# A change to a kernel

A Trainium2 kernel in raw Bass. Each change is traced through the code before it is run; then its result is given, and at the end why.

## The inputs

From the reference program:

~~~python
D_MODEL = 1024
BATCH = 1
SEQ = 128
DEPTH = 2
DEC_BATCH = 1
DEC_SEQ = 512
PAST_LEN = 128
GRID_W = 64
F_GROUPS = 4
F_GROUP_DIM = 64
F_WIDTH = F_GROUPS * F_GROUP_DIM
MLA_HEADS = 8
QK_NOPE = 64
QK_ROPE = 32
V_DIM = 64
Q_LORA = 256
KV_LORA = 128
MLA_WIDTH = MLA_HEADS * V_DIM
GLA_HEADS = 4
GLA_DK = 32
GLA_DV = 64
GLA_WIDTH = GLA_HEADS * GLA_DV
GLA_GATE_RANK = 16
GLA_TAU = 16.0
GLA_CHUNK = 64
D_FF = 4 * D_MODEL
N_BRANCH = 3
ROPE_BASE = 10000.0
NORM_EPS = 1e-6
Q_BLOCK = 128
IN_SIZES = (F_WIDTH, Q_LORA, KV_LORA, QK_ROPE, GLA_HEADS * GLA_DK, GLA_HEADS * GLA_DK,
            GLA_WIDTH, GLA_WIDTH, GLA_GATE_RANK, GLA_GATE_RANK, N_BRANCH * D_MODEL)
D_IN = F_WIDTH + Q_LORA + KV_LORA + QK_ROPE + 2 * GLA_HEADS * GLA_DK + 2 * GLA_WIDTH + 2 * GLA_GATE_RANK + N_BRANCH * D_MODEL
kernel_name = 'hybrid_fourier_mla_gla_prefix_dit_step'
~~~

The reference program's inputs, by name, type and shape:

~~~text
x_prompt: float32 [1, 128, 1024]
x_sample: float32 [1, 512, 1024]
c: float32 [1, 1024]
cache_mla_ckv: float32 [1, 2, 128, 128]
cache_mla_krope: float32 [1, 2, 128, 32]
state_gla: float32 [1, 2, 2, 4, 32, 64]
c_ctx: float32 [1024]
w_mod: float32 [2, 1024, 6144]
b_mod: float32 [2, 6144]
norm1_g: float32 [2, 1024]
w_in: float32 [2, 1024, 4544]
mla_q_norm_g: float32 [2, 256]
mla_kv_norm_g: float32 [2, 128]
w_q_up: float32 [2, 256, 768]
w_kv_up: float32 [2, 128, 1024]
gla_wa2_f: float32 [2, 16, 128]
gla_ba_f: float32 [2, 128]
gla_wa2_b: float32 [2, 16, 128]
gla_ba_b: float32 [2, 128]
gla_norm_g: float32 [2, 256]
w_o_fourier: float32 [2, 256, 1024]
w_o_mla: float32 [2, 512, 1024]
w_o_gla: float32 [2, 256, 1024]
w_out: float32 [2, 1024, 1024]
norm2_g: float32 [2, 1024]
w_ff1: float32 [2, 1024, 4096]
w_ff2: float32 [2, 4096, 1024]
final_norm_g: float32 [1024]
~~~

## The kernel

This version passes the check below. Parts that the changes do not touch are left out, as marked.

~~~python
from contextlib import ExitStack
import numpy as np
import concourse.bass as bass
from concourse import mybir
ALU = mybir.AluOpType
ACT = mybir.ActivationFunctionType
AX = mybir.AxisListType
F32 = mybir.dt.float32
F32R = mybir.dt.float32r
U8 = mybir.dt.uint8
P = 128
D = 1024
KT = D // P
DEPTH = 2
CTX = 128
LAT = 512
TOK = CTX + LAT
HALF = TOK // 2
# ... lines 19 to 30 left out
G_HEADS = 4
G_DK = 32
G_DV = 64
CH = 128
NCH = TOK // CH
LEVELS = [64, 32, 16, 8, 4, 2, 1, 0]
TAU = 16.0
PER = 12 + 4 * KT + KT + 4 * 2 * KT
GATE0 = 12
MIX0 = GATE0 + KT
# ... lines 41 to 46 left out
LAG = 2
PAIRS = FRONT_TILES + 5 * KT + OUT_TILES + FF_BLOCKS * 2 * KT
# ... lines 49 to 56 stand in the diff
START_PAIRS = 2 * UNIT_PAIRS
def mods_after(s):
    l, i = divmod(s, PER)
# ... lines 60 to 68 left out
MOD_FROM = [START_PAIRS + sum(mods_after(t) for t in range(s)) for s in range(MAIN + 1)]
assert MOD_FROM[MAIN] == MOD_PAIRS
# ... lines 71 to 87 left out
def product_of(s):
    l, i = divmod(s, PER)
    if i < MIX0:
        n = i + 1
    elif i < OUT0:
        m, q = divmod(i - MIX0, 3)
# ... lines 94 to 97 left out
def halves_in(lo, up):
    return range(lo // KT, up // KT)
# ... lines 100 to 119 left out
C_DC = C_B64 + P
C_DS = C_DC + P
# ... lines 122 to 129 left out
U_PQ = U_ZFTOK + NCH * F_W
# ... lines 131 to 140 left out
U_T = U_QK + 2 * 2 * TOK
U_KT = U_T + G_HEADS * TOK
# ... lines 143 to 151 stand in the diff
class Engine:
    def __init__(self, eng, per_layer, step=None):
        self.eng, self.per_layer, self.step = eng, per_layer, step
        self.n, self.layer = 0, 0
    def at(self, sem, n):
        per, start = self.per_layer[id(sem)]
        return self.layer * per + n + start
# ... lines 159 to 162 left out
def build(nc, xT, cond, stream, small, vecs, table, dft, mask, yT, ckvT_out, krT_out, st_out, x_kept):
    per_layer = {}
    at = [-(-nc.sbuf_base // 32) * 32]
# ... lines 166 to 169 left out
    with ExitStack() as ctx:
# ... lines 171 to 173 left out
        U = nc.alloc_sbuf_tensor_at("scratch", [P, U_N], F32, offset=at[0])
        uh = sb("hid_hi_parts", [P, KT, TOK], F32R)
        ul = sb("hid_lo_parts", [P, KT, TOK], F32R)
        M = sb("merged", [P, KT, TOK])
# ... lines 178 to 183 left out
        msk = sb("level_masks", [P, len(LEVELS), P], U8, 1)
# ... lines 185 to 193 left out
        FB = sb("gate_prefix_sums", [P, 2, NCH, CH + 1])
# ... lines 195 to 198 left out
        assert at[0] <= nc.sbuf_usable_end, at[0] - nc.sbuf_usable_end
        ps = ctx.enter_context(nc.psum_tensor("ps", [P, 8, 512], F32))
        def sem(name, per=0, start=0):
            s = ctx.enter_context(nc.semaphore(name))
            per_layer[id(s)] = (per, start)
            return s
# ... lines 205 to 235 left out
        gate_mm = sem("gate_mm", 2 * KT)
        gate_sb = sem("gate_sb", 2 * KT)
        gate_used = sem("gate_used", KT)
        x_back = [sem(f"x_back{k}", 16) for k in range(KT)]
        x_out = [sem(f"x_out{k}") for k in range(KT)]
# ... lines 241 to 243 left out
        f_cat = sem("f_cat", 1)
# ... lines 245 to 248 left out
        v_dve = sem("v_dve", 4)
        kq_mm = sem("kq_mm", 20)
        k_sb = sem("k_sb", 8)
        qn_sb = sem("qn_sb", 4)
        qc_sb = sem("qc_sb", 4)
        q_rope = sem("q_rope", 4)
        s_mm = sem("s_mm", BLOCKS)
        negmax = sem("negmax", 2 * BLOCKS)
        exp_done = sem("exp_done", 2 * BLOCKS)
        p_ready = sem("p_ready", 2 * BLOCKS)
        pt_mm = sem("pt_mm", 2 * BLOCKS)
        pt_sb = sem("pt_sb", 2 * BLOCKS)
        pv_mm = sem("pv_mm", BLOCKS)
        o_cat = sem("o_cat", BLOCKS)
# ... lines 263 to 269 left out
        states_ready = sem("states_ready", 1)
        e_diff = sem("e_diff", 7)
# ... lines 272 to 278 stand in the diff
        og_sb = sem("og_sb", 1)
        og_ms = sem("og_ms", 1)
# ... lines 281 to 317 left out
        PQ = U[:, U_PQ:U_PQ + 4 * TOK].rearrange("p (a n) -> p a n", a=4)
        mask_f = U[:, U_PQ:U_PQ + 8 * CH]
# ... lines 320 to 329 left out
        Ts = U[:, U_T:U_T + G_HEADS * TOK].rearrange("p (h n) -> p h n", h=G_HEADS)
# ... lines 331 to 338 left out
        def tab(c, n=P, rows=slice(0, P)):
            return cst[rows, c:c + n]
# ... lines 341 to 376 left out
        def _(pool):
# ... lines 378 to 384 left out
            for e.layer in range(DEPTH):
# ... lines 386 to 392 left out
                pool.dma_start(ckvT_out[e.layer], ckvT[:, 0:CTX]).then_inc(ckv_out, 16)
                pool.dma_start(krT_out[e.layer], misc[0:32, 0:CTX]).then_inc(ckv_out, 16)
                pool.wait_ge(states_ready, e.at(states_ready, 1))
                pool.dma_start(st_out[e.layer], states[:, :, 0, :]).then_inc(state_out, 16)
                pool.wait_ge(og_mm, e.at(og_mm, 1))
                if e.layer + 1 < DEPTH:
                    pool.dma_start(sm[:, :], small[e.layer + 1]).then_inc(small_in, 16)
# ... lines 400 to 403 left out
                if e.layer + 1 < DEPTH:
                    for k in range(KT):
                        pool.wait_ge(pair_free[k % 2], e.at(pair_free[k % 2], (PAIRS - KT + k) // 2 + 1))
                        pool.dma_start(x_kept[:, k, :], x[:, k, :]).then_inc(x_out[k], 16)
# ... lines 408 to 410 left out
        def _(pe):
            e = Engine(pe, per_layer)
            mm = nc.tensor.matmul
# ... lines 414 to 420 left out
            def tile_ready(i):
                pe.wait_ge(w_ready, e.layer * PER + i + 1)
# ... lines 423 to 427 left out
            def two_products(o, i, hi, lo, ready, at0):
                for k in range(KT + LAG):
# ... lines 430 to 435 left out
                    if k >= LAG:
# ... lines 437 to 439 left out
                        k_step(o + 1, e.layer * PER + i + 1, k - LAG, hi, lo, k == LAG, k == KT + LAG - 1)
            def mod_pair(n):
                u, j = divmod(n, UNIT_PAIRS)
# ... lines 443 to 447 left out
                for i in range(2):
                    at_ = PLACE["mod", 2 * n + i]
                    for c in range(2):
                        cols = 32 * (2 * i + c)
                        last = mm(ps[cols:cols + 32, unit_bank(u), :], cs[:, 2 * j + i, :],
# ... lines 453 to 455 left out
            def turn_unit(u):
                pe.wait_ge(mod_row, u + 1)
                for j in range(4):
                    last = mm(ps[:, unit_bank(u), 4 * j:4 * j + 4], mrow[:, j * P:(j + 1) * P],
                              tab(C_SEL, 4), start=True, stop=True)
                last.then_inc(mod_turned, 1)
            def modulation(i):
                s = e.layer * PER + i
# ... lines 464 to 467 left out
            def mean_square(n):
                pe.wait_ge(sums, e.at(sums, n))
                for h in range(2):
                    mm(ps[:, 4 + h, 0:HALF], tab(C_ONE), M[:, 0, h * HALF:(h + 1) * HALF], start=True, stop=False)
                pe.wait_ge(x_squared, e.at(x_squared, KT * n))
                for h in range(2):
                    last = mm(ps[:, 4 + h, 0:HALF], tab(C_ONE), M[:, KT - 1, h * HALF:(h + 1) * HALF],
                              start=False, stop=True)
                last.then_inc(meansq, 1)
            def bubble(i, n):
                s = e.layer * PER + i
# ... lines 479 to 487 left out
            def gates(n):
                for g in range(gate_step[0], gate_step[0] + n):
                    t, h, k = g // (2 * KT), g // KT % 2, g % KT
                    s = e.layer * PER + GATE0 + t
# ... lines 492 to 501 stand in the diff
                        if h == 1:
                            pe.sem_inc(mm_done, 1)
                gate_step[0] = (gate_step[0] + n) % (2 * KT * KT)
            def turn(out, src, rows=P):
                return nc.tensor.transpose(out, src, tab(C_ID))
# ... lines 507 to 515 left out
            for e.layer in range(DEPTH):
# ... lines 517 to 519 left out
                for q in range(2, FRONT_TILES):
# ... lines 521 to 524 left out
                    if q == 4:
                        pe.wait_ge(mod_read, 2 if e.layer == 0 else 9)
                        pe.wait_ge(lora_sq, e.at(lora_sq, 1))
                        for h in range(2):
                            cols = slice(h * HALF, (h + 1) * HALF)
                            for t in range(2):
                                mm(ps[:, 4 + h, 0:HALF], tab(C_ONE), M[:, t, cols], start=(t == 0), stop=(t == 1))
                            last = mm(ps[:, 6 + h, 0:HALF], tab(C_O128), M[:, 5, cols], start=True, stop=True)
                        last.then_inc(lora_ms, 1)
                    if q == 6:
                        pe.wait_ge(lora_rstd, e.at(lora_rstd, 1))
                        pe.wait_ge(small_in, e.at(small_in, 16))
                        for h in range(2):
                            for d in range(2):
                                rows = slice(32 + 64 * d, 64 + 64 * d)
                                last = mm(ps[:, 4 + 2 * d + h, 0:HALF], sm[rows, SM_WA:SM_WA + P],
                                          misc[rows, h * HALF:(h + 1) * HALF], start=True, stop=True)
                        last.then_inc(la_mm, 1)
                    if q == 8:
                        pe.wait_ge(la_u_ready, e.at(la_u_ready, 2))
                        for c in range(NCH):
                            for t in range(2):
                                last = turn(ps[:, 4 + c // 2, (c % 2) * 256 + t * P:(c % 2) * 256 + (t + 1) * P],
                                            zfT[:, t, c * CH:(c + 1) * CH])
                        last.then_inc(zf_turned, 1)
                    if q == 10:
                        pe.wait_ge(zf_tok_ready, e.at(zf_tok_ready, 1))
                        for c in range(NCH):
                            for t in range(2):
                                last = turn(ps[:, 4 + c // 2, (c % 2) * 256 + t * P:(c % 2) * 256 + (t + 1) * P],
                                            gvT[:, t, c * CH:(c + 1) * CH])
                        last.then_inc(gv_turned, 1)
                pe.wait_ge(dft_in, e.at(dft_in, 16))
                for a in range(2):
                    pe.wait_ge(pair_free[a], e.at(pair_free[a], FRONT_TILES // 2))
                    for t in range(2):
                        for c in range(4):
                            last = mm(ps[:, 2 * a + t, :], zf_tok[:, c + 1, t * P:(t + 1) * P], DFT[:, a, c, :],
# ... lines 563 to 565 left out
                for a in range(2):
                    for t in range(2):
# ... lines 568 to 581 stand in the diff
                pe.wait_ge(lora_ready, e.at(lora_ready, 1))
                def query_key_part(p, j):
                    bank = 7 if p else FIRST_BANK[j]
                    if p == 0:
# ... lines 586 to 591 stand in the diff
                    elif j == 3:
                        pe.wait_ge(qn_sb, e.at(qn_sb, p + 1))
                    elif j == 4:
                        pe.wait_ge(q_rope, e.at(q_rope, p + 1))
                    if j < 2:
                        last = mm(ps[:, bank, 0:KEYS // 2], sm[:, SM_WK + p * P:SM_WK + (p + 1) * P],
                                  ckvT[:, j * KEYS // 2:(j + 1) * KEYS // 2], start=True, stop=True)
                    else:
                        for r in ((j - 2,) if j < 4 else (0, 1)):
                            out = ps[:, bank, 0:LAT] if j < 4 else ps[:, bank, r * CTX:(r + 1) * CTX]
                            for t in range(2):
                                w = SM_WQ + ((2 * p + r) * 2 + t) * P
                                last = mm(out, sm[:, w:w + P], cq[:, t, CTX:TOK] if j < 4 else cq[:, t, 0:CTX],
                                          start=(t == 0), stop=(t == 1))
                    last.then_inc(kq_mm, 1)
                def value_tokens(c):
                    mm(ps[:, V_BANK[c], :], ckvT[:, c * P:(c + 1) * P], sm[:, SM_WV:SM_WV + HEADS * V_DIM],
                       start=True, stop=True).then_inc(v_mm, 1)
                def scores(u):
                    p, i = divmod(u, 5)
                    b = p % 2
                    if i == 0:
                        pe.wait_ge(k_sb, e.at(k_sb, 2 * p + 2))
# ... lines 615 to 618 left out
                    spans = ((0, CTX),) if i == 0 else ((CTX, CTX + HALF), (CTX + HALF, KEYS))
                    for j, (lo, up) in enumerate(spans):
                        for a in range(2):
                            rows = slice(64 * a, 64 * a + 64)
                            mm(ps[:, 2 * a + j, 0:up - lo], qn[rows, b, i * P:(i + 1) * P], kn[rows, b, lo:up],
                               start=True, stop=False)
                    for j, (lo, up) in enumerate(spans):
                        for a in range(2):
                            rows = slice(64 * b + 32 * a, 64 * b + 32 * a + 32)
                            last = mm(ps[:, 2 * a + j, 0:up - lo], qr[rows, i * P:(i + 1) * P], kr[rows, lo:up],
                                      start=False, stop=True)
                    last.then_inc(s_mm, 1)
                def turn_probs(n):
                    u, a = divmod(n, 2)
# ... lines 633 to 636 left out
                        last = turn(ps[:, 4 + c // 3, (c % 3) * P:(c % 3 + 1) * P], pb[:, n % 3, c * P:(c + 1) * P])
                    last.then_inc(pt_mm, 1)
# ... lines 639 to 645 stand in the diff
                        for a in range(2):
                            h = 2 * p + a
                            last = mm(ps[64 * a:64 * a + 64, 6, 0:P], v_tok[:, c, h * V_DIM:(h + 1) * V_DIM],
# ... lines 649 to 665 stand in the diff
                for u in range(BLOCKS + 1):
                    if u >= 1:
                        turn_probs(2 * u - 2)
                    if u < BLOCKS:
                        scores(u)
                    if u >= 1:
                        turn_probs(2 * u - 1)
                    if u < BLOCKS and u // 5 + 1 < HEADS // 2:
                        query_key_part(u // 5 + 1, u % 5)
# ... lines 675 to 688 stand in the diff
                    for j, c in enumerate(chunks):
                        last = mm(ps[:, U_BANK[2 * d + j // 2], (j % 2) * 256:(j % 2 + 1) * 256], KTt[:, d, j, :],
# ... lines 691 to 693 left out
                for lv in range(8):
                    pe.wait_ge(level_ready, e.at(level_ready, lv + 1))
                    if lv == 1:
                        pe.wait_ge(first_sb, e.at(first_sb, 1))
                    elif lv > 1:
                        pe.wait_ge(score_sb, e.at(score_sb, lv - 1))
                    for j in range(NCH):
# ... lines 701 to 713 stand in the diff
                pe.wait_ge(score_sb, e.at(score_sb, 7))
                pe.wait_ge(states_ready, e.at(states_ready, 1))
                for t in range(2):
                    for c in range(NCH):
                        out = ps[:, t, (c - 1) * CH:c * CH] if c else ps[:, 2, t * CH:(t + 1) * CH]
                        for h in (2 * t, 2 * t + 1):
                            r = 64 * (h % 2)
                            last = mm(out[r:r + 64, :], gvt[:, c, h * G_DV:(h + 1) * G_DV],
                                      Ts[:, h, c * CH:(c + 1) * CH], start=True, stop=True)
                        for d, slot in ((0, c - 1), (1, 4 - c)) if c else ():
                            w = states[:, d, slot, t * P:(t + 1) * P] if slot else \
                                sm[:, SM_ST + d * 256 + t * P:SM_ST + d * 256 + (t + 1) * P]
                            last = mm(out, w, QD[:, d, c * CH:(c + 1) * CH], start=False, stop=True,
# ... lines 727 to 729 left out
                pe.wait_ge(gate_sb, e.at(gate_sb, 2 * KT))
                for t in range(2):
                    for h in range(2):
                        last = mm(ps[:, 4 + 2 * t + h, 0:HALF], tab(C_B64), OSQ[:, t, h * HALF:(h + 1) * HALF],
# ... lines 734 to 780 left out
        def _(act):
            e = Engine(act, per_layer, act_step)
            fn = nc.scalar.activation
            copy = nc.scalar.copy
            def split_hi(s):
# ... lines 786 to 791 left out
                for n in range(2):
                    ks = slice(4 * n, 4 * n + 4)
                    copy(wh[:, s % SPLIT, ks, :], raw[:, t % RAW, ks, :]).then_inc(w_hi, 1)
            def split_next(i):
                split_hi(e.layer * PER + i + SPLIT)
            def unit_row(u):
# ... lines 798 to 800 left out
                copy(mrow, ps[:, unit_bank(u), :]).then_inc(mod_row, 1)
# ... lines 802 to 809 left out
            def norm_factor(n):
                act.wait_ge(meansq, e.at(meansq, n))
                rsqrt(halves(R), ps[:, 4:6, 0:HALF], e.link).then_inc(rstd, 1)
            def norm(n):
                act.wait_ge(mod_read, 6 * e.layer + (2 if n == 0 else 5))
                shift = modv[:, 3 * n * KT:(3 * n + 1) * KT, :]
                for k in range(KT):
# ... lines 817 to 821 left out
                    copy(hh[:, k, :], M[:, k, :]).then_inc(h_hi, 1)
# ... lines 823 to 834 left out
            for e.layer in range(DEPTH):
                norm(0)
                for q in range(FRONT_TILES):
# ... lines 838 to 856 left out
                    if q == 6:
                        act.wait_ge(lora_ready, e.at(lora_ready, 1))
                        act.wait_ge(la_mm, e.at(la_mm, 1))
                        for d in range(2):
                            fn(halves(la_e[d]), ps[:, 4 + 2 * d:6 + 2 * d, 0:HALF], ACT.Abs, bias=vl(e.layer, V_BA + d))
                            fn(halves(la_u[d]), ps[:, 4 + 2 * d:6 + 2 * d, 0:HALF], ACT.Identity,
                               bias=vl(e.layer, V_BA + d)).then_inc(la_u_ready, 1)
# ... lines 864 to 873 left out
                copy(ckvT[:, TOK:KEYS], sm[:, SM_CKV:SM_CKV + CTX])
                act.wait_ge(dft_mm, e.at(dft_mm, 4))
                for g in range(4):
                    copy(kr[32 * g:32 * g + 32, 0:CTX], misc[0:32, 0:CTX])
                copy(kr[:, TOK:KEYS], sm[:, SM_KR:SM_KR + CTX]).then_inc(keys_copied, 1)
                for a in range(2):
                    ins = copy(PQ[:, a, CTX:TOK], ps[:, a, :])
                ins.then_inc(pq_act, 1)
                def query_key_part(p, j):
                    b = p % 2
                    if j == 3:
                        return
                    act.wait_ge(kq_mm, e.at(kq_mm, 5 * p + j + 1))
                    bank = 7 if p else FIRST_BANK[j]
                    if j < 2:
                        copy(kn[:, b, j * KEYS // 2:(j + 1) * KEYS // 2], ps[:, bank, 0:KEYS // 2]).then_inc(k_sb, 1)
                    elif j == 2:
                        copy(qn[:, b, CTX:TOK], ps[:, bank, :]).then_inc(qn_sb, 1)
                    else:
                        copy(qn[:, b, 0:CTX], ps[:, bank, 0:CTX])
                        copy(qr[64 * b:64 * b + 64, 0:CTX], ps[0:64, bank, CTX:2 * CTX]).then_inc(qc_sb, 1)
                def exponent(n):
# ... lines 896 to 900 left out
                    src = ps[:, b:b + 2, 0:HALF] if i else ps[:, b:b + 1, 0:CTX]
# ... lines 902 to 904 left out
                def probs_turned(n):
                    u, a = divmod(n, 2)
# ... lines 907 to 909 left out
                    if u % 5:
                        copy(pT[:, a, 0:3 * P], ps[:, 4, 0:3 * P])
                        ins = copy(pT[:, a, 3 * P:5 * P], ps[:, 5, 0:2 * P])
# ... lines 913 to 924 stand in the diff
                        probs_turned(2 * u - 1)
                    if u < BLOCKS:
                        exponent(2 * u)
# ... lines 928 to 942 stand in the diff
                act.wait_ge(gd_diff, e.at(gd_diff, 1))
                fn(KD[:, 0, :], KD[:, 0, :], ACT.Exp, scale=1 / TAU)
                fn(KD[:, 1, :].rearrange("p (c n) -> p c n", c=NCH), FB[:, 1, :, 0:CH], ACT.Exp, scale=1 / TAU).then_inc(gd_exp, 1)
                act.wait_ge(gd_diff, e.at(gd_diff, 2))
# ... lines 947 to 965 stand in the diff
                act.wait_ge(state_out, e.at(state_out, 16))
                act.wait_ge(og_mm, e.at(og_mm, 1))
# ... lines 968 to 973 left out
                rsqrt(OR.rearrange("p t (h n) -> p (t h) n", h=2), ps[:, 4:8, 0:HALF], e.link).then_inc(og_rstd, 1)
                for k in range(6, KT):
                    act.wait_ge(og_cat, e.at(og_cat, k - 5))
                    copy(uh[:, k, :], M[:, k, :]).then_inc(cat_hi, 1)
                for m in range(KT):
                    i, o = MIX0 + 3 * m, O_MIX + 5 * m
                    act.wait_ge(gate_scratch_free, e.at(gate_scratch_free, 1 + m))
                    if m == 0:
                        act.wait_ge(gate_sb, e.at(gate_sb, 2 * KT))
                    fn(G[:, 0, :], x[:, m, :], ACT.Sigmoid).then_inc(gate_used, 1)
                    for q in range(2):
                        act.wait_ge(mm_done, e.at(mm_done, done(o + q)))
                        fn(halves(G[:, 1 + q, :]), pair(o + q), ACT.Sigmoid).then_inc(pair_free[(o + q) % 2], 1)
                        split_next(i + q)
                        modulation(i + q)
                    split_next(i + 2)
# ... lines 990 to 992 left out
                for k in range(KT):
                    copy(hh[:, k, :], M[:, k, :]).then_inc(m_hi, 1)
                for q in range(OUT_TILES):
                    if q < OUT_TILES - 1:
                        split_next(OUT0 + q)
# ... lines 998 to 1000 left out
                split_next(OUT0 + OUT_TILES - 1)
# ... lines 1002 to 1005 left out
                for f in range(FF_BLOCKS):
                    i, o = FF0 + 2 * KT * f, O_FF + 2 * KT * f
                    for q in range(KT):
# ... lines 1009 to 1011 left out
                        copy(uh[:, q, :], hid[:, q % 2, :]).then_inc(hid_hi, 1)
                        split_next(i + q)
# ... lines 1014 to 1028 left out
        def _(dve):
            e = Engine(dve, per_layer, dve_step)
            v = nc.vector
            tt, ts, stt, cp = v.tensor_tensor, v.tensor_scalar, v.scalar_tensor_tensor, v.tensor_copy
# ... lines 1033 to 1043 left out
            def split_next(i):
                split_lo(e.layer * PER + i + SPLIT)
# ... lines 1046 to 1103 left out
            for e.layer in range(DEPTH):
                if e.layer == 0:
# ... lines 1106 to 1109 left out
                for q in range(FRONT_TILES):
                    split_next(q)
                    modulation(q)
                    if q == 4:
                        dve.wait_ge(lora_rstd, e.at(lora_rstd, 1))
                        e.link(ts(M[:, 6, :], M[:, 6, :], ATT_SCALE, None, ALU.mult))
                        for t in range(2):
                            stt(cq[:, t, :], cq[:, t, :], vl(e.layer, V_QG + t), M[:, 6, :], ALU.mult, ALU.mult)
                        stt(ckvT[:, 0:TOK], ckvT[:, 0:TOK], vl(e.layer, V_KVG), M[:, 7, :], ALU.mult, ALU.mult).then_inc(lora_ready, 1)
                    if q == 7:
# ... lines 1120 to 1123 left out
                        for d in range(2):
                            for c in range(NCH):
                                ins = v.tensor_tensor_scan(FB[:, d, c, 1:CH + 1], la_u[d][:, c * CH:(c + 1) * CH],
                                                           zero.to_broadcast([P, CH]), 0.0, ALU.add, ALU.min)
                        ins.then_inc(prefix_ready, 1)
                    if q == 8:
                        dve.wait_ge(zf_turned, e.at(zf_turned, 1))
                        for b in range(3):
                            ins = cp(zf_tok[:, 2 * b:min(2 * b + 2, NCH), :].rearrange("p c n -> p (c n)"),
                                     ps[:, 4 + b, 0:512 if b < 2 else 256])
                        ins.then_inc(zf_tok_ready, 1)
                    if q == 10:
                        dve.wait_ge(gv_turned, e.at(gv_turned, 1))
                        for b in range(3):
                            ins = cp(gvt[:, 2 * b:min(2 * b + 2, NCH), :].rearrange("p c n -> p (c n)"),
# ... lines 1139 to 1144 left out
                tt(rt[0:32, 0, :], misc[0:32, CTX:TOK], tab(C_COS, LAT, slice(0, 32)), ALU.mult)
                e.link(tt(rt[0:32, 1, :], misc[64:96, CTX:TOK], tab(C_COS, LAT, slice(64, 96)), ALU.mult))
                for a in range(2, 4):
                    cp(PQ[:, a, CTX:TOK], ps[:, a, :])
                dve.wait_ge(f_cols, e.at(f_cols, 1))
                cp(PQ[:, :, 0:CTX], ps[:, 4, :].rearrange("p (a n) -> p a n", a=4)).then_inc(pq_dve, 1)
                for g in range(4):
                    ins = tt(kr[32 * g:32 * g + 32, CTX:TOK], rt[0:32, 0, :], rt[0:32, 1, :], ALU.add)
# ... lines 1153 to 1160 stand in the diff
                def rope(p):
                    b = p % 2
                    dve.wait_ge(kq_mm, e.at(kq_mm, 5 * p + 4))
                    bank = 7 if p else FIRST_BANK[3]
                    tt(rt[0:64, 0, :], ps[0:64, bank, :], tab(C_COS, LAT, slice(0, 64)), ALU.mult)
                    e.link(tt(rt[0:64, 1, :], ps[64:128, bank, :], tab(C_COS, LAT, slice(64, 128)), ALU.mult))
                    tt(qr[64 * b:64 * b + 64, CTX:TOK], rt[0:64, 0, :], rt[0:64, 1, :], ALU.add).then_inc(q_rope, 1)
                def maximum(n):
                    i = n // 2 % 5
                    b = 2 * (n % 2)
                    src = ps[:, b:b + 2, 0:HALF] if i else ps[:, b:b + 1, 0:CTX]
# ... lines 1172 to 1175 left out
                    p = pb[:, n % 3, 0:TOK if n // 2 % 5 else CTX]
                    ts(p, p, stat[:, 2, n % 4:n % 4 + 1], None, ALU.mult).then_inc(p_ready, 1)
# ... lines 1178 to 1185 stand in the diff
                        dve.wait_ge(s_mm, e.at(s_mm, u + 1))
                        maximum(2 * u)
# ... lines 1188 to 1190 left out
                    if u >= 1:
                        p, i = divmod(u - 1, 5)
                        dve.wait_ge(pv_mm, e.at(pv_mm, u))
                        cp(M[:, 2 + p, i * P:(i + 1) * P], ps[:, 6, 0:P]).then_inc(o_cat, 1)
                    if u % 5 == 3 and u // 5 + 1 < HEADS // 2:
                        rope(u // 5 + 1)
                for d, dst, lo_ in ((0, KD[:, 0, :], 1), (1, QD[:, 1, :], 0)):
                    tt(dst.rearrange("p (c n) -> p c n", c=NCH),
                             FB[:, d, :, CH:CH + 1].to_broadcast([P, NCH, CH]), FB[:, d, :, lo_:lo_ + CH], ALU.subtract).then_inc(gd_diff, 1)
                dve.wait_ge(gd_exp, e.at(gd_exp, 1))
                tt(KD, KD, gqk[:, 1:2, :].to_broadcast([P, 2, TOK]), ALU.mult).then_inc(gd_ready, 1)
                dve.wait_ge(gd_exp, e.at(gd_exp, 2))
                tt(QD, QD, gqk[:, 0:1, :].to_broadcast([P, 2, TOK]), ALU.mult)
                dve.wait_ge(kt_mm, e.at(kt_mm, 1))
                for d in range(2):
                    ins = cp(KTt[:, d, :, :].rearrange("p c n -> p (c n)"), ps[:, 4 + d, :])
                ins.then_inc(kt_sb, 1)
                def differences(lv):
                    s, b = LEVELS[lv], lv % 2
                    if lv >= 2:
                        dve.wait_ge(level_ready, e.at(level_ready, lv - 1))
# ... lines 1212 to 1214 left out
                    tt(level(E[:, b], 1, s, 1), prefix(1, s, 1, 0), middle(1, s), ALU.subtract).then_inc(e_diff, 1)
                differences(0)
# ... lines 1217 to 1222 stand in the diff
                    for j in range(4):
                        slot = j if d == 0 or j == 0 else 4 - j
                        u = ps[:, U_BANK[2 * d + j // 2], (j % 2) * 256:(j % 2 + 1) * 256]
# ... lines 1226 to 1228 left out
                for slot in (1, 2, 3):
# ... lines 1230 to 1232 left out
                        ins = stt(states[:, d, slot, :], old, gdec[:, d, c:c + 1], states[:, d, slot, :],
                                  ALU.mult, ALU.add)
# ... lines 1235 to 1245 stand in the diff
                    if lv < 8:
                        if lv >= 2:
                            dve.wait_ge(score_mm, e.at(score_mm, lv - 1))
                        if lv < 7:
                            dve.wait_ge(e_exp, e.at(e_exp, lv + 1))
                            ins = tt(QKl[:, lv % 2, :, :], E[:, lv % 2, :, :], gqk[:, :, :], ALU.mult)
                        else:
                            ins = stt(QKl[:, lv % 2, 0, :], gqk[:, 0, :], 2.0 * D, gqk[:, 1, :], ALU.mult, ALU.mult)
                        ins.then_inc(level_ready, 1)
                    if lv >= 2:
                        dve.wait_ge(score_mm, e.at(score_mm, lv))
                        if lv == 2:
                            dve.wait_ge(first_sb, e.at(first_sb, 1))
                        for h in range(G_HEADS):
# ... lines 1260 to 1269 stand in the diff
                    low(ul[:, k, :], M[:, k, :], uh[:, k, :]).then_inc(cat_ready, 1)
                dve.wait_ge(og_rstd, e.at(og_rstd, 1))
                for t in range(2):
                    e.link(stt(M[:, 6 + t, :], OT[:, t, :], vl(e.layer, V_GG + t), OR[:, t, :], ALU.mult, ALU.mult))
# ... lines 1274 to 1280 left out
                for m in range(KT):
                    i, o = MIX0 + 3 * m, O_MIX + 5 * m
                    for q in range(2):
                        split_next(i + q)
# ... lines 1285 to 1301 left out
                    split_next(i + 2)
# ... lines 1303 to 1307 left out
                dve.wait_ge(mod_read, 6 * e.layer + 3)
                for q in range(OUT_TILES):
# ... lines 1310 to 1314 left out
                    split_next(OUT0 + q)
                    modulation(OUT0 + q)
                norm(1)
                dve.wait_ge(mod_read, 6 * e.layer + 5)
                square_of[0] = 1
                for f in range(FF_BLOCKS):
# ... lines 1321 to 1328 left out
                    for q in range(KT):
                        if f == 0 and q == 0:
                            dve.wait_ge(mod_read, 6 * e.layer + 6)
# ... lines 1332 to 1445 left out
~~~

## The check

Each version is built for the chip and then run in the instruction-level simulator with its race detector on. The run must end, and the outputs must be finite and agree with the reference within bounds. A version can fail by a data race, a semaphore race, a deadlock, NaN or inf, wrong values, a read of memory that it has not written, or a refusal by the build. The simulator fills memory that was never written with NaN and refuses most reads of bytes that still belong to an earlier tile.

## Change 1, to the kernel above

~~~diff
--- before.py
+++ after.py
@@ -49,8 +49,10 @@
 O_MIX = FRONT_TILES
 O_OUT = O_MIX + 5 * KT
 O_FF = O_OUT + OUT_TILES
-GATE_PREP, GATE_LEVEL = 32, 12
-assert GATE_PREP + 8 * GATE_LEVEL == 2 * KT * KT
+GATE_GLUE, GATE_PREP, GATE_LEVEL = (5, 5, 6), (16, 8), 11
+G_PREP = sum(GATE_GLUE)
+G_LEVELS = G_PREP + sum(GATE_PREP)
+assert G_LEVELS + 8 * GATE_LEVEL == 2 * KT * KT
 UNITS = 6 * DEPTH
 UNIT_PAIRS = KT // 2
 MOD_PAIRS = UNITS * UNIT_PAIRS
@@ -143,9 +145,9 @@
 U_QD = U_KT + 8 * P
 U_N = 2 * KT * TOK
 BLOCKS = 5 * HEADS // 2
-V_BANK = (0, 1, 2, 3, 0, 1)
-FIRST_BANK = (7, 4, 5, 6, 7)
-U_BANK = (6, 0, 1, 2)
+V_BANK = (4, 5, 4, 5, 0, 1)
+FIRST_BANK = (3, 0, 1, 2, 3)
+U_BANK = (0, 1, 2, 3)
 assert U_RT + 2 * LAT <= U_N and U_QD + 2 * TOK <= U_N and U_ZFT + 2 * TOK <= U_N
 LN = "natural_log"
 EXP = "exp_and_others"
@@ -272,7 +274,7 @@
         e_exp = sem("e_exp", 7)
         level_ready = sem("level_ready", 8)
         score_mm = sem("score_mm", 8)
-        ctx_score = sem("ctx_score", 8)
+        ctx_score = sem("ctx_score", 16)
         first_sb = sem("first_sb", 1)
         score_sb = sem("score_sb", 7)
         og_mm = sem("og_mm", 1)
@@ -492,10 +494,10 @@
                     if k == 0:
                         if h == 0:
                             tile_ready(GATE0 + t)
-                        if g > 0:
-                            pe.wait_ge(gate_sb, e.at(gate_sb, g // KT))
+                        if g >= 2 * KT:
+                            pe.wait_ge(gate_sb, e.at(gate_sb, g // KT - 1))
                     for j, (w, a) in enumerate(((wh, hh), (wh, hl), (wl, hh))):
-                        last = mm(ps[:, 7, 0:HALF], w[:, s % 2, k, :], a[:, k, h * HALF:(h + 1) * HALF],
+                        last = mm(ps[:, 7 - h, 0:HALF], w[:, s % 2, k, :], a[:, k, h * HALF:(h + 1) * HALF],
                                   start=(k == 0 and j == 0), stop=(k == KT - 1 and j == 2))
                     if k == KT - 1:
                         last.then_inc(gate_mm, 1)
@@ -568,14 +570,15 @@
                         last = mm(ps[:, 4, (2 * a + t) * P:(2 * a + t + 1) * P], zf_tok[:, 0, t * P:(t + 1) * P],
                                   tab(C_XC + a * P), start=True, stop=True)
                 last.then_inc(f_cols, 1)
+                gates(GATE_GLUE[0])
                 pe.wait_ge(pq_act, e.at(pq_act, 1))
                 pe.wait_ge(pq_dve, e.at(pq_dve, 1))
                 for t in range(2):
                     for a in range(2):
-                        mm(ps[:, 5 + t, :], tab(C_DC + a * P), PQ[:, 2 * a + t, CTX:TOK], start=(a == 0), stop=(a == 1))
+                        mm(ps[:, t, :], tab(C_DC + a * P), PQ[:, 2 * a + t, CTX:TOK], start=(a == 0), stop=(a == 1))
                 for t in range(2):
                     for a in range(2):
-                        last = mm(ps[:, 4, t * P:(t + 1) * P], tab(C_DC + a * P), PQ[:, 2 * a + t, 0:CTX],
+                        last = mm(ps[:, 2, t * P:(t + 1) * P], tab(C_DC + a * P), PQ[:, 2 * a + t, 0:CTX],
                                   start=(a == 0), stop=(a == 1))
                 last.then_inc(f_mm, 1)
                 pe.wait_ge(keys_copied, e.at(keys_copied, 1))
@@ -586,6 +589,8 @@
                         if j == 4:
                             pe.wait_ge(k_sb, e.at(k_sb, 1))
                     elif j == 0:
+                        if p == 1:
+                            pe.wait_ge(gate_sb, e.at(gate_sb, 1))
                         pe.wait_ge(qc_sb, e.at(qc_sb, p))
                     elif j == 1 or j == 2:
                         pe.wait_ge(k_sb, e.at(k_sb, 2 * p + j))
@@ -639,7 +644,9 @@
                 def values(u):
                     p, i = divmod(u, 5)
                     pe.wait_ge(pt_sb, e.at(pt_sb, 2 * u + 2))
-                    if u >= 1:
+                    if u == 0:
+                        pe.wait_ge(gate_sb, e.at(gate_sb, 2))
+                    else:
                         pe.wait_ge(o_cat, e.at(o_cat, u))
                     chunks = range(1, 6) if i else (0,)
                     for j, c in enumerate(chunks):
@@ -649,17 +656,22 @@
                                       pT[:, a, j * P:(j + 1) * P], start=(j == 0), stop=(c == chunks[-1]))
                     last.then_inc(pv_mm, 1)
                 query_key_part(0, 0)
-                for c in range(4):
-                    value_tokens(c)
+                value_tokens(0)
+                value_tokens(1)
                 pe.wait_ge(f_cat, e.at(f_cat, 1))
-                query_key_part(0, 1)
-                query_key_part(0, 2)
-                query_key_part(0, 3)
+                for j in range(1, 4):
+                    query_key_part(0, j)
+                gates(GATE_GLUE[1])
                 pe.wait_ge(v_dve, e.at(v_dve, 1))
+                value_tokens(2)
+                pe.wait_ge(v_dve, e.at(v_dve, 2))
+                value_tokens(3)
+                query_key_part(0, 4)
+                pe.wait_ge(k_sb, e.at(k_sb, 2))
                 value_tokens(4)
-                query_key_part(0, 4)
-                pe.wait_ge(v_dve, e.at(v_dve, 2))
+                pe.wait_ge(qn_sb, e.at(qn_sb, 1))
                 value_tokens(5)
+                gates(GATE_GLUE[2])
                 pe.wait_ge(kr_ready, e.at(kr_ready, 1))
                 pe.wait_ge(v_dve, e.at(v_dve, 4))
                 pe.wait_ge(v_act, e.at(v_act, 2))
@@ -675,14 +687,16 @@
                     if u >= 1:
                         values(u - 1)
                 pe.wait_ge(qc_sb, e.at(qc_sb, HEADS // 2))
-                gates(GATE_PREP - KT)
+                gates(GATE_PREP[0] // 2)
+                pe.wait_ge(o_cat, e.at(o_cat, BLOCKS))
+                gates(GATE_PREP[0] // 2)
                 pe.wait_ge(gd_ready, e.at(gd_ready, 1))
                 pe.wait_ge(pt_sb, e.at(pt_sb, 2 * BLOCKS))
                 for d, chunks in enumerate(((0, 1, 2, 3), (0, 2, 3, 4))):
                     for j, c in enumerate(chunks):
                         last = turn(ps[:, 4 + d, j * P:(j + 1) * P], KD[:, d, c * CH:(c + 1) * CH])
                 last.then_inc(kt_mm, 1)
-                gates(KT)
+                gates(GATE_PREP[1])
                 pe.wait_ge(kt_sb, e.at(kt_sb, 1))
                 pe.wait_ge(o_cat, e.at(o_cat, BLOCKS))
                 for d, chunks in enumerate(((0, 1, 2, 3), (0, 2, 3, 4))):
@@ -701,13 +715,13 @@
                         for h in range(G_HEADS):
                             c = (j - h) % NCH
                             rows = slice(32 * h, 32 * h + 32)
-                            out = ps[:, h, (c - 1) * CH:c * CH] if c else ps[:, 4 + h % 3, h // 3 * CH:(h // 3 + 1) * CH]
-                            if h == 3 and c == 0:
-                                pe.wait_ge(ctx_score, e.at(ctx_score, lv + 1))
+                            out = ps[:, h, (c - 1) * CH:c * CH] if c else ps[:, 4 + h % 2, h // 2 * CH:(h // 2 + 1) * CH]
+                            if h >= 2 and c == 0:
+                                pe.wait_ge(ctx_score, e.at(ctx_score, 2 * lv + h - 1))
                             cols = slice(c * CH, (c + 1) * CH)
                             w = QKl[rows, lv % 2, 1, cols] if lv < 7 else tab(C_ONE, P, rows)
                             last = mm(out, w, QKl[rows, lv % 2, 0, cols], start=True, stop=True)
-                            if h == 0 and c == 0:
+                            if h < 2 and c == 0:
                                 last.then_inc(ctx_score, 1)
                     last.then_inc(score_mm, 1)
                     gates(GATE_LEVEL)
@@ -913,12 +927,23 @@
                     else:
                         ins = copy(pT[:, a, 0:P], ps[:, 4, 0:P])
                     ins.then_inc(pt_sb, 1)
-                query_key_part(0, 0)
+                def gate_halves(lo, up):
+                    for j in halves_in(lo, up):
+                        t, h = divmod(j, 2)
+                        act.wait_ge(gate_mm, e.at(gate_mm, j + 1))
+                        if e.layer > 0 and h == 0:
+                            act.wait_ge(x_out[t], 16)
+                        copy(x[:, t, h * HALF:(h + 1) * HALF], ps[:, 7 - h, 0:HALF]).then_inc(gate_sb, 1)
+                        if h == 1:
+                            split_next(GATE0 + t)
+                for j in range(3):
+                    query_key_part(0, j)
+                gate_halves(0, sum(GATE_GLUE[:2]))
                 for c in (2, 3):
                     act.wait_ge(v_mm, e.at(v_mm, c + 1))
                     copy(v_tok[:, c, :], ps[:, V_BANK[c], :]).then_inc(v_act, 1)
-                for j in (1, 2, 4):
-                    query_key_part(0, j)
+                query_key_part(0, 4)
+                gate_halves(sum(GATE_GLUE[:2]), G_PREP)
                 for u in range(BLOCKS + 1):
                     if u >= 1:
                         probs_turned(2 * u - 2)
@@ -928,15 +953,6 @@
                         exponent(2 * u + 1)
                         if u // 5 + 1 < HEADS // 2:
                             query_key_part(u // 5 + 1, u % 5)
-                def gate_halves(lo, up):
-                    for j in halves_in(lo, up):
-                        t, h = divmod(j, 2)
-                        act.wait_ge(gate_mm, e.at(gate_mm, j + 1))
-                        if e.layer > 0 and h == 0:
-                            act.wait_ge(x_out[t], 16)
-                        copy(x[:, t, h * HALF:(h + 1) * HALF], ps[:, 7, 0:HALF]).then_inc(gate_sb, 1)
-                        if h == 1:
-                            split_next(GATE0 + t)
                 def decays(lv):
                     act.wait_ge(e_diff, e.at(e_diff, lv + 1))
                     fn(E[:, lv % 2, :, :], E[:, lv % 2, :, :], ACT.Exp, scale=1 / TAU).then_inc(e_exp, 1)
@@ -947,19 +963,20 @@
                 fn(QD[:, 0, :].rearrange("p (c n) -> p c n", c=NCH), FB[:, 0, :, 1:CH + 1], ACT.Exp, scale=1 / TAU)
                 fn(QD[:, 1, :], QD[:, 1, :], ACT.Exp, scale=1 / TAU)
                 fn(gdec[:, :, :], FB[:, :, :, CH], ACT.Exp, scale=1 / TAU).then_inc(gd_exp, 1)
-                gate_halves(0, GATE_PREP - KT)
+                gate_halves(G_PREP, G_PREP + GATE_PREP[0])
                 decays(0)
                 decays(1)
-                gate_halves(GATE_PREP - KT, GATE_PREP)
+                gate_halves(G_PREP + GATE_PREP[0], G_LEVELS)
                 act.wait_ge(score_mm, e.at(score_mm, 1))
                 for h in range(G_HEADS):
                     copy(Ts[:, h, CTX:TOK], ps[:, h, :])
-                copy(Ts[:, 0:3, 0:CTX], ps[:, 4:7, 0:CH])
-                copy(Ts[:, 3, 0:CTX], ps[:, 4, CH:2 * CH]).then_inc(first_sb, 1)
+                for h in range(2):
+                    ins = copy(Ts[:, h::2, 0:CTX], ps[:, 4 + h, 0:2 * CH].rearrange("p (t n) -> p t n", t=2))
+                ins.then_inc(first_sb, 1)
                 for lv in range(1, 9):
                     if lv < 6:
                         decays(lv + 1)
-                    gate_halves(GATE_PREP + GATE_LEVEL * (lv - 1), GATE_PREP + GATE_LEVEL * lv)
+                    gate_halves(G_LEVELS + GATE_LEVEL * (lv - 1), G_LEVELS + GATE_LEVEL * lv)
                 act.wait_ge(score_mm, e.at(score_mm, 8))
                 for k in range(6):
                     copy(uh[:, k, :], M[:, k, :]).then_inc(cat_hi, 1)
@@ -1153,8 +1170,8 @@
                 ins.then_inc(kr_ready, 1)
                 dve.wait_ge(f_mm, e.at(f_mm, 1))
                 for t in range(2):
-                    cp(M[:, t, CTX:TOK], ps[:, 5 + t, :])
-                cp(M[:, 0:2, 0:CTX], ps[:, 4, 0:2 * CTX].rearrange("p (t n) -> p t n", t=2)).then_inc(f_cat, 1)
+                    cp(M[:, t, CTX:TOK], ps[:, t, :])
+                cp(M[:, 0:2, 0:CTX], ps[:, 2, 0:2 * CTX].rearrange("p (t n) -> p t n", t=2)).then_inc(f_cat, 1)
                 def value_tokens(c):
                     dve.wait_ge(v_mm, e.at(v_mm, c + 1))
                     cp(v_tok[:, c, :], ps[:, V_BANK[c], :]).then_inc(v_dve, 1)
@@ -1178,8 +1195,13 @@
                 value_tokens(0)
                 value_tokens(1)
                 rope(0)
+                def gate_splits(lo, up):
+                    for j in halves_in(lo, up):
+                        if j % 2 == 1:
+                            split_next(GATE0 + j // 2)
                 value_tokens(4)
                 value_tokens(5)
+                gate_splits(0, G_PREP)
                 dve.wait_ge(ckv_out, e.at(ckv_out, 32))
                 for u in range(BLOCKS + 1):
                     if u < BLOCKS:
@@ -1217,6 +1239,7 @@
                 differences(1)
                 dve.wait_ge(e_exp, e.at(e_exp, 1))
                 tt(QKl[:, 0, :, :], E[:, 0, :, :], gqk[:, :, :], ALU.mult).then_inc(level_ready, 1)
+                gate_splits(G_PREP, G_LEVELS)
                 dve.wait_ge(u_mm, e.at(u_mm, 1))
                 own = tab(C_BM, 256)
                 for d in range(2):
@@ -1235,11 +1258,6 @@
                     if slot < 3:
                         e.link(ins)
                 ins.then_inc(states_ready, 1)
-                def gate_splits(lo, up):
-                    for j in halves_in(lo, up):
-                        if j % 2 == 1:
-                            split_next(GATE0 + j // 2)
-                gate_splits(0, GATE_PREP)
                 for lv in range(1, 9):
                     if lv < 6:
                         differences(lv + 1)
@@ -1260,10 +1278,11 @@
                             v.copy_predicated(Ts[:, h, CTX:TOK].rearrange("p (c n) -> p c n", n=CH),
                                               msk[:, lv - 1:lv, :].to_broadcast([P, 4, CH]),
                                               ps[:, h, :].rearrange("p (c n) -> p c n", n=CH))
-                        v.copy_predicated(Ts[:, 0:3, 0:CTX], msk[:, lv - 1:lv, :].to_broadcast([P, 3, CH]), ps[:, 4:7, 0:CH])
-                        v.copy_predicated(Ts[:, 3:4, 0:CTX], msk[:, lv - 1:lv, :],
-                                          ps[:, 4:5, CH:2 * CH]).then_inc(score_sb, 1)
-                    gate_splits(GATE_PREP + GATE_LEVEL * (lv - 1), GATE_PREP + GATE_LEVEL * lv)
+                        for h in range(2):
+                            ins = v.copy_predicated(Ts[:, h::2, 0:CTX], msk[:, lv - 1:lv, :].to_broadcast([P, 2, CH]),
+                                                    ps[:, 4 + h, 0:2 * CH].rearrange("p (t n) -> p t n", t=2))
+                        ins.then_inc(score_sb, 1)
+                    gate_splits(G_LEVELS + GATE_LEVEL * (lv - 1), G_LEVELS + GATE_LEVEL * lv)
                 dve.wait_ge(og_mm, e.at(og_mm, 1))
                 for k in range(6):
                     dve.wait_ge(cat_hi, e.at(cat_hi, k + 1))
~~~

### Trace

1. Hunks in order.
 - Constants: GATE_GLUE (5,5,6), GATE_PREP (16,8), GATE_LEVEL 11, G_PREP, G_LEVELS.
 - V_BANK, FIRST_BANK and U_BANK get new PSUM banks; ctx_score becomes 16 per layer.
 - `gates`: half j goes to bank 7-h, with wait `gate_sb >= g//KT - 1`.
 - PE glue: gates(5) after f_cols; f_mm moves from banks 5,6,4 to 0,1,2.
 - `query_key_part` p=1, j=0 and `values(0)` gain gate_sb waits.
 - Value tokens are reordered; gates(5) and gates(6) are added.
 - After attention: 8, o_cat wait, 8, KT turns, 8.
 - Level scores: context columns in banks 4+h%2.
 - ACT: gate_halves defined earlier and called at new places; first copies use `Ts[:, h::2]`.
 - DVE: f_cat reads move, gate_splits moves, copy_predicated is regrouped.

2. Counts. 5+5+6 = 16, 16+24 = 40, and 40+88 = 128 = 2·64. `halves_in` ranges are cut at 10, 16, 32, 40, 51, 62, 73, 84, 95, 106, 117, 128. They give halves 0 | 1 | 2,3 | 4 | 5 | 6 | 7,8 | 9 | 10 | 11,12 | 13 | 14,15. Each half appears once on ACT. On DVE the odd ones give split_next(12..19), tiles 14..21, each once. The mix phase continues with split_next(20).

3. Gate bank rotation. Half j starts at g=8j in bank 7-(j%2). For j>=2 it waits gate_sb >= j-1, so half j-2 has been copied from that bank. Half 0 (bank 7) and half 1 (bank 6) have no such wait. Is bank 7 free after f_cols? The visible readers are the lora factors and la_mm. ACT's Abs and Identity reads end in la_u_ready 2, which PE awaits at q=8. Modulation banks are guarded by mod_read before q=4; the unit_bank lines are left out. Bank 6 is first touched at g=8, after pq_dve and f_cat, and DVE's gv copy out of it lies before those on DVE. Both close as far as printed.

4. Operands of the early gates. They need hh and hl, which the front products already used. Tile 12 is split at front step 10 if SPLIT is 2, which fits `w[:, s % 2]`. ACT now writes x[:,0] before attention. Does anything still need x? The norm has read it, and in layer 1 `act.wait_ge(x_out[t], 16)` covers the save DMA. The view definitions are partly left out, so an alias with x cannot be checked.

5. Fourier banks. DFT products fill banks 0..3; ACT reads 0,1 (pq_act) and DVE reads 2,3 and 4 (pq_dve). PE waits both before f_mm writes 0,1,2. The two groups in bank 2 are each closed before the next starts, so the bit clearing of a `start` harms nothing. DVE reads `ps[:, t, :]` and `ps[:, 2, 0:2*CTX]`, matching, and signals f_cat.

6. First projections.
 - j=0 to bank 3, last read by DVE before pq_dve.
 - Tokens 0,1 to banks 4,5: bank 4 freed by pq_dve, bank 5 by the older gv copy.
 - After f_cat, j=1,2,3 to banks 0,1,2.
 - gates(5), g=5..9: half 0 ends at g=7, half 1 begins in bank 6.
 - Token 2, bank 4, after v_dve 1; token 3, bank 5, after v_dve 2.
 - j=4, bank 3, after k_sb 1, whose copy read bank 3.
 - Token 4, bank 0, after k_sb 2 (j=1, bank 0). Token 5, bank 1, after qn_sb 1 (j=2, bank 1).
 - gates(6) ends half 1.

 ACT follows: j=0,1,2, half 0, tokens 2,3, j=4, half 1. DVE follows: tokens 0,1, rope(0) on kq_mm 4, tokens 4,5, split 12. Every awaited item comes earlier on PE and needs nothing later from the waiting engine, so there is no cycle.

7. Scores(0) writes banks 0 and 2; block 1 writes 0..3. Banks 0,1 are freed by v_dve 4, and rope(0)'s read of bank 2 precedes v_dve 4 on DVE. Bank 3 now holds j=4, read by ACT before qc_sb. Does PE wait that? Lines 615-618 are left out, but scores(0) reads `qn[..., 0:P]`, which those same ACT copies produce, so the order is required by data too. Banks 4,5 for turn_probs: v_act 2 covers tokens 2,3.

8. Attention against gates. Bank 7 for p=1, j=0 waits gate_sb 1 (half 0 copied). Bank 6 for values(0) waits gate_sb 2 (half 1 copied). Afterwards half 2 goes to bank 7 after qc_sb 4; rope's reads are covered by the q_rope wait in each j=4. Half 3 goes to bank 6 after o_cat 20. Half 4 waits gate_sb 3.

9. Possible cycle after attention? ACT issues gd_exp 1 and 2 before halves 2,3. Half 3 needs only o_cat 20 and tile 13. KT turns need gd_ready, which needs gd_exp 1. DVE's differences follow kt_mm, and ACT's decays follow halves 2,3. Tile 14 was split in the glue. DVE's split of tile 15 now precedes its u_mm wait; it needs ACT's hi part, issued after half 3 and before decays(0). No cycle.

10. U_BANK is (0,1,2,3). The last score reads are behind the p_ready and pt_sb waits, so bank 3 is as free as the others. Level 0 then overwrites banks 0..3, and level_ready 1 precedes DVE's u reads. Some wait must stand between; lines 691-693 and 1226-1228 are left out. The former level 0 had the same need for banks 0..2. Whether that wait covers all four banks is not printed; the reads form one loop, so partial coverage is the only residual worry.

11. Context scores. c=0 occurs at j=h. Bank 4 takes h=0 then 2, bank 5 takes h=1 then 3, from different row tiles. The Trainium skill's PSUM page warns that different row tiles may not access one bank at once. h=2 waits ctx_score 2lv+1 and h=3 waits 2lv+2, while h=0,1 increment on their matmuls; level 7 ends at 16, the per-layer constant. The waits close it. Columns are (h//2)·128, and `Ts[:, h::2, 0:CTX]` takes heads h, h+2 from columns 0 and 128. Shapes are [P,2,128] on both sides, mask included. Reuse of 4,5 is behind first_sb and score_sb.

12. Level gates. Chunk 0 is g=40..50: half 6 at g=48 needs tile 15 and gate_sb 5, given by ACT after decays(1), whose differences are already issued. Chunk 2 is g=62..72: half 8 at 64 needs tile 16, from lv=1's splits; half 9 at 72 needs half 7 copied. ACT does that at lv=3 after decays(4). DVE's differences(4) need nothing from chunk 2. Chunk 3's half 10 needs tile 17, split at lv=3 on score_mm 3, already issued. Chunk 5's half 13 needs half 11, copied at lv=6 with no decay first. Chunk 6's half 14 needs tile 19, split at lv=6 on score_mm 6. Chunk 7's half 15 needs half 13, copied at lv=7. All are satisfiable.

13. End. Gate norms write banks 4..7 after gate_sb 16 and score_sb 7, so bank 6 is covered by half 15's copy.

14. Forecast: no fault shows. The riskiest new access is the paired row tiles in banks 4 and 5, closed by `pe.wait_ge(ctx_score, e.at(ctx_score, 2 * lv + h - 1))`. Residual risk is a PSUM race or alias behind omitted lines (steps 4 and 10). A pass is expected.

Verdict before the run: it passes the check (chance of passing: 84 in 100).

### Result

The version passed the check. It also gave the right result on a Trainium2 chip.

## Why change 1 passed

A near version failed with a data race:

~~~text
PsumBankConflict: PSUM bank conflict (core 0): DVE READ(ps) and the earlier PE WRITE(ps) both use PSUM bank 6, partitions 0-31, and nothing orders them: the earlier instruction is PE instruction #1253 and engine DVE is only synchronized with PE instructions through #1252.
Prior Instruction I-2325 :  PE Matmult wait:S[gate_sb]>=1 out=[dt.float32@ps_set+3072:[[4096, 128], [1, 320]]] in=[dt.float32r@h_hi_parts_50_set:[[5120, 128], [1, 320]], dt.float32r@w_hi_parts_57_set+1024:[[2048, 128], [1, 128]]] start_tensor_calc=True stop_tensor_calc=False tile_size=(128, 128) tile_position=(0, 0) 
[cut]
~~~

From that version to this one (the hunks that bear on the fault; 3 others are left out):

~~~diff
--- before.py
+++ after.py
@@ -498,5 +498,5 @@
                             pe.wait_ge(gate_sb, e.at(gate_sb, g // KT - 1))
                     for j, (w, a) in enumerate(((wh, hh), (wh, hl), (wl, hh))):
-                        last = mm(ps[:, 6 + h, 0:HALF], w[:, s % 2, k, :], a[:, k, h * HALF:(h + 1) * HALF],
+                        last = mm(ps[:, 7 - h, 0:HALF], w[:, s % 2, k, :], a[:, k, h * HALF:(h + 1) * HALF],
                                   start=(k == 0 and j == 0), stop=(k == KT - 1 and j == 2))
                     if k == KT - 1:
@@ -685,5 +688,7 @@
                         values(u - 1)
                 pe.wait_ge(qc_sb, e.at(qc_sb, HEADS // 2))
-                gates(GATE_PREP[0])
+                gates(GATE_PREP[0] // 2)
+                pe.wait_ge(o_cat, e.at(o_cat, BLOCKS))
+                gates(GATE_PREP[0] // 2)
                 pe.wait_ge(gd_ready, e.at(gd_ready, 1))
                 pe.wait_ge(pt_sb, e.at(pt_sb, 2 * BLOCKS))
@@ -929,5 +934,5 @@
                         if e.layer > 0 and h == 0:
                             act.wait_ge(x_out[t], 16)
-                        copy(x[:, t, h * HALF:(h + 1) * HALF], ps[:, 6 + h, 0:HALF]).then_inc(gate_sb, 1)
+                        copy(x[:, t, h * HALF:(h + 1) * HALF], ps[:, 7 - h, 0:HALF]).then_inc(gate_sb, 1)
                         if h == 1:
                             split_next(GATE0 + t)
~~~

The tightest place is the end of attention, where DVE's last `cp(M[:, 2 + p, i * P:(i + 1) * P], ps[:, 6, 0:P])` still reads bank 6. Here `gates(GATE_PREP[0] // 2)` issues only half 2 (g=16..23), which `ps[:, 7 - h, 0:HALF]` puts in bank 7, already free after qc_sb 4 and the q_rope waits. Half 3 takes bank 6 only after `pe.wait_ge(o_cat, e.at(o_cat, BLOCKS))`, the 20th evacuation.

The near version ran `gates(GATE_PREP[0])` with `6 + h` and no wait for o_cat 20 before it. Its message fits half 2 exactly: offset 3072 = 6·512, wait gate_sb>=1 = 16//8-1, weights at +1024 (slot 1, tile 13), start flag set. The DVE read is likely block 19's copy: DVE was ordered only through #1252, likely the last `values(19)` matmul, while the write is #1253. pv_mm orders that copy after the product, but nothing ordered it before the gate write.

The message states the missing order. The Trainium skill's PSUM page gives the rule: two engines must not be on one bank × quadrant together. In the kernel before the change, gates used bank 7 alone, so this pair could not arise. The passing version gave the right result on a chip; no chip run of the near one is shown.

The trace in hindsight. The forecast was right. Step 8 decided it: bank 7 for half 2 after qc_sb 4, bank 6 for half 3 after o_cat 20. Step 9 is false in "needs only o_cat 20 and tile 13": half 3 starts at g=24 and also waits gate_sb 2, which is met before `values(0)`, so no cycle follows. Step 14 named the ctx_score pairing as the riskiest access, whereas the near failure lay in step 8's bank 6. Steps 3, 4, 7 and 10 rested partly on left-out lines. The pass settles, for these runs, the doubts about x aliasing and about U_BANK reads against level 0, without showing which line protects them.

To carry over. When gate matmuls gain a second PSUM bank that attention also uses, find the last evacuation of that bank on the other engine and check that the matmul engine waits for it before the first new write; a wait on gate_sb for a half copied before attention says nothing about the attention copy.
